# A change to a kernel

A Trainium2 kernel in raw Bass. Each change is traced through the code before it is run; then its result is given, and at the end why.

## The inputs

From the reference program:

~~~python
D_MODEL = 1024
BATCH = 1
SEQ = 1024
DEPTH = 2
CTX_LEN = 256
GRID_W = 64
NORM_EPS = 1e-6
MLSTM_WIDTH = 512
MLSTM_HEADS = 4
MLSTM_HEAD_DIM = MLSTM_WIDTH // MLSTM_HEADS
MLSTM_CHUNK = 64
RWKV_WIDTH = 512
RWKV_HEAD_DIM = 64
RWKV_HEADS = RWKV_WIDTH // RWKV_HEAD_DIM
RWKV_DECAY_LORA = 64
RWKV_ICLR_LORA = 64
RWKV_LN_EPS = 64e-5
HGRN_WIDTH = 512
HGRN_HEADS = 4
HGRN_CHUNK = 32
HYENA_WIDTH = 512
HYENA_BANDS = 16
HYENA_POS_DIM = 1 + 2 * HYENA_BANDS
HYENA_FILTER_HIDDEN = 64
HYENA_SIN_FREQ = 1.0
HYENA_FAST_DECAY = 0.3
HYENA_SLOW_DECAY = 1.5
HYENA_TARGET = 1e-2
HYENA_MOD_SHIFT = 0.05
EVEN_SPLITS = (MLSTM_WIDTH,) * 5 + (4 * MLSTM_HEADS,) + (RWKV_WIDTH,) * 4 + (2 * RWKV_DECAY_LORA, 2 * RWKV_ICLR_LORA)
EVEN_IN = sum(EVEN_SPLITS)
ODD_SPLITS = (HGRN_WIDTH,) * 5 + (HYENA_WIDTH,) * 4
ODD_IN = sum(ODD_SPLITS)
MIX_WIDTH_EVEN = MLSTM_WIDTH + RWKV_WIDTH
MIX_WIDTH_ODD = HGRN_WIDTH + HYENA_WIDTH
kernel_name = 'hybrid_mlstm_rwkv7_hgrn2_hyena_dit'
~~~

The reference program's inputs, by name, type and shape:

~~~text
x: float32 [1, 1024, 1024]
c: float32 [1, 1024]
ctx: float32 [1, 256, 1024]
c_ctx: float32 [1024]
l0_norm_g: float32 [1024]
l0_mod_w: float32 [1024, 3072]
l0_mod_b: float32 [3072]
l0_w_in: float32 [1024, 4880]
l0_w_out: float32 [1024, 1024]
l0_mlstm_conv_w: float32 [3, 1024]
l0_mlstm_gate_b: float32 [16]
l0_mlstm_norm_g: float32 [512]
l0_rwkv_mu: float32 [3, 512]
l0_rwkv_w0: float32 [2, 512]
l0_rwkv_w_up: float32 [2, 64, 512]
l0_rwkv_a0: float32 [2, 512]
l0_rwkv_a_up: float32 [2, 64, 512]
l0_rwkv_k_k: float32 [512]
l0_rwkv_k_a: float32 [512]
l0_rwkv_r_k: float32 [8, 64]
l0_rwkv_ln_w: float32 [512]
l0_rwkv_ln_b: float32 [512]
hgrn_lower_bounds: float32 [2, 512]
l1_norm_g: float32 [1024]
l1_mod_w: float32 [1024, 3072]
l1_mod_b: float32 [3072]
l1_w_in: float32 [1024, 4608]
l1_w_out: float32 [1024, 1024]
l1_hgrn_norm_g: float32 [512]
l1_hyena_short_w: float32 [3, 1536]
l1_hyena_short_b: float32 [1536]
l1_hyena_w1: float32 [33, 64]
l1_hyena_b1: float32 [64]
l1_hyena_w2: float32 [64, 64]
l1_hyena_b2: float32 [64]
l1_hyena_w3: float32 [64, 1024]
l1_hyena_bias: float32 [512]
final_norm_g: float32 [1024]
~~~

## The kernel

This version passes the check below. Parts that the changes do not touch are left out, as marked.

~~~python
from contextlib import ExitStack
import numpy as np
import concourse.bass as bass
from concourse import mybir
F32 = mybir.dt.float32
U32 = mybir.dt.uint32
ALU = mybir.AluOpType
ACT = mybir.ActivationFunctionType
AX = mybir.AxisListType
P = 128
D = 1024
KT = D // P
CTX, LAT = 256, 1024
TOK = CTX + LAT
TILES = TOK // P
CTX_TILES = CTX // P
W = 512
WT = W // P
GRID_W = 64
GRID_H = LAT // GRID_W
EPS = 1e-6
GROUPS = ((0, 256), (256, 512), (768, 512))
BANK = 512
M_HEADS, M_CHUNK = 4, 128
R_HEADS, R_DIM, R_CHUNK = 8, 64, 64
R_LN_EPS = 64e-5
GATE_ROWS = 36
def columns(spec):
    at, where = 0, {}
# ... lines 30 to 56 left out
            r = d * M_HEADS + h
            a[32 * d + h, 2 * P + r * P:2 * P + (r + 1) * P] = 1
    return a
class Program:
    SEMAPHORES_KEPT_FREE = 40
    def __init__(self, nc, ctx, dram):
        self.nc, self.ctx, self.dram = nc, ctx, dram
        scratch = lambda name, shape: nc.dram_tensor(f"scratch_{name}", shape, F32).ap()
        self.scratch = {"mix": scratch("mix", [KT, P, TOK]), "spill": scratch("spill", [4, WT, P, TOK]),
# ... lines 66 to 72 stand in the diff
        self.psum = ctx.enter_context(nc.psum_tensor("psum", [P, 8, BANK], F32))
        self.consts = self.keep("consts", [P, N_CONSTS])
        self.params = self.keep("params", [P, N_PARAMS])
        self.silu = self.keep("silu", [P, KT, 2])
    def keep(self, name, shape, dtype=F32):
        return self.ctx.enter_context(self.nc.sbuf_tensor(name, shape, dtype))
    def begin_stage(self):
        self.stages += 1
        if self.free < self.SEMAPHORES_KEPT_FREE:
# ... lines 82 to 89 left out
    def semaphores(self, name, n):
        return [self.semaphore(f"{name}{i}") for i in range(n)]
    def const(self, name, rows=P):
        at, width = CONSTS[name]
        return self.consts[0:rows, at:at + width]
    def param(self, name, i, rows=P):
        at = PARAMS[name][0] + i
        return self.params[0:rows, at:at + 1]
# ... lines 98 to 106 left out
def stage_modulated_norm(p, x, hT, ahead):
    nc = p.nc
    SLOTS, GROUPS_OF_ROWS, LATE_TILES = 4, 4, 3
    MOD, TURNED = 0, 6
    p.begin_stage()
    weight_loaded = p.semaphores("mod_weight_loaded", SLOTS)
# ... lines 113 to 120 left out
    x_loaded = p.semaphores("norm_x_loaded", SLOTS)
# ... lines 122 to 126 left out
    turned = p.semaphore("norm_turned")
# ... lines 128 to 135 left out
    with ExitStack() as local:
        sb = lambda name, shape: local.enter_context(nc.sbuf_tensor(name, shape, F32))
        weight = sb("mod_weight", [P, SLOTS, 2 * D])
        silu = p.silu
        bias, rows = sb("mod_bias", [P, BANK]), sb("mod_rows", [P, BANK])
# ... lines 141 to 144 left out
        with nc.Block() as block:
            @block.sync
            def _(sp):
                def load_x(i):
                    if i >= SLOTS:
                        sp.wait_ge(turned, i - SLOTS + 1)
                    sp.dma_start(xt[:, i % SLOTS, :], x(i)).then_inc(x_loaded[i % SLOTS], 16)
                def load_weight(k):
                    if k >= SLOTS:
                        sp.wait_ge(products_ready, k - SLOTS + 1)
                    sp.dma_start(weight[:, k % SLOTS, :], mod_w[:, k, 0:2 * D]).then_inc(weight_loaded[k % SLOTS], 16)
# ... lines 156 to 165 left out
                sp.dma_start(ahead, p.dram["l0_w_in"].rearrange("(k p) n -> p k n", p=P)[:, :, 0:W]).then_inc(ahead_loaded, 16)
                sp.wait_ge(ahead_loaded, 16)
            @block.tensor
            def _(pe):
                def shift_and_scale(k):
                    pe.wait_ge(weight_loaded[k % SLOTS], 16 * (k // SLOTS + 1))
                    for g in range(GROUPS_OF_ROWS):
                        last = nc.tensor.matmul(p.psum[group_rows(g), MOD, :], silu[:, k, :], weight[:, k % SLOTS, g * BANK:(g + 1) * BANK],
                                                start=(k == 0), stop=(k == KT - 1))
                    last.then_inc(products_ready, 1)
                def turn(i):
# ... lines 177 to 182 left out
                    last.then_inc(turned, 1)
# ... lines 184 to 214 left out
            def _(dve):
# ... lines 216 to 224 left out
                def copy(i):
                    dve.wait_ge(turned, i + 1)
# ... lines 227 to 235 left out
                nc.vector.memset(rows[:, :], 0.0).then_inc(cleared, 1)
# ... lines 237 to 249 left out
                cols = p.psum[:, MOD + 1, :].rearrange("p (c m) -> p c m", m=P)
# ... lines 251 to 269 left out
def stage_project(p, name, hT, w_dram, jobs, finish={}, silu={}, store={}, loads=(), save=None, lower={}, ahead=None, gate=None):
    nc = p.nc
    SLOTS = 2
    BANKS = 7 if gate else 8
# ... lines 274 to 278 left out
    gate_weight_loaded = p.semaphores("project_gate_weight_loaded", GATE_SLOTS)
# ... lines 280 to 285 left out
    stored = p.semaphores("project_stored", WT)
    side_loaded = p.semaphore("project_side_loaded")
    saved = p.semaphore("project_saved")
    weight_loaded = p.semaphores("project_weight_loaded", SLOTS)
    products_ready = p.semaphore("project_products_ready")
    copied = p.semaphore("project_copied")
    w_view = w_dram.rearrange("(k p) n -> p k n", p=P)
# ... lines 293 to 312 left out
    with ExitStack() as local:
        weight = local.enter_context(nc.sbuf_tensor(f"project_weight_{name}", [P, SLOTS, KT, W], F32))
        with nc.Block() as block:
            @block.sync
            def _(sp):
                for b, (col, width, *_) in enumerate(jobs):
# ... lines 319 to 325 left out
                    sp.dma_start(weight[:, slot, :, 0:width], src).then_inc(weight_loaded[slot], 16)
            @block.tensor
            def _(pe):
# ... lines 329 to 336 left out
                for b, job in enumerate(jobs):
                    slot = (b - early) % SLOTS
                    if b >= early:
                        pe.wait_ge(weight_loaded[slot], 16 * ((b - early) // SLOTS + 1))
                    for rows, n, operands, _ in units(job):
                        if u >= BANKS:
                            pe.wait_ge(copied, u - BANKS + 1)
# ... lines 344 to 394 left out
                                nc.vector.tensor_tensor(gate["rows"][group_rows(g), :], p.psum[group_rows(g), BANKS, :],
                                                        gate["bias"][group_rows(g), :], ALU.add).then_inc(gate_rows, 1)
            @block.gpsimd
            def _(pool):
                if gate:
# ... lines 400 to 403 left out
                    for k in range(KT):
                        if k >= GATE_SLOTS:
                            pool.wait_ge(gate_products, k - GATE_SLOTS + 1)
                        nc.gpsimd.dma_start(gate["weight"][:, k % GATE_SLOTS, :], mod_w[:, k, 2 * D:3 * D]).then_inc(gate_weight_loaded[k % GATE_SLOTS], 16)
                    for g in range(GATE_GROUPS):
                        pool.wait_ge(gate_rows, g + 1)
                        nc.gpsimd.dma_start(gate["dram"][:, g * BANK:(g + 1) * BANK], gate["rows"][group_rows(g), :]).then_inc(gate_stored, 16)
# ... lines 411 to 431 left out
def conv3(nc, then, dst, src, taps):
    before, here, after = taps
    then(nc.vector.tensor_scalar(dst, src, here, None, ALU.mult))
    for a, n in ((0, CTX), (CTX, LAT)):
# ... lines 436 to 447 left out
        last = p.nc.tensor.transpose(p.psum[:, bank, h * P:(h + 1) * P], y[:, t, h * P:(h + 1) * P], p.const("ident"))
# ... lines 449 to 458 left out
def stage_turn_back(p, y, tiles, scale, shift, factor, mix, first, offset=0, turn=turned_tile):
    nc = p.nc
    p.begin_stage()
    turned = p.semaphore("back_turned")
# ... lines 463 to 465 left out
    with ExitStack() as local:
        mixT = local.enter_context(nc.sbuf_tensor(f"back_mixT{first}_{len(tiles)}", [P, WT, TOK], F32))
        with nc.Block() as block:
            @block.tensor
            def _(pe):
                for i, t in enumerate(tiles):
                    if i >= 8:
                        pe.wait_ge(copied, WT * (i - 7))
                    turn(p, y, t, i % 8).then_inc(turned, 1)
            @block.scalar
            def _(act):
                for i, t in enumerate(tiles):
                    act.wait_ge(turned, i + 1)
# ... lines 479 to 483 left out
            def _(pool):
                if factor is not None:
                    for i, t in enumerate(tiles):
# ... lines 487 to 497 left out
R_CHUNKS = TOK // R_CHUNK
# ... lines 499 to 501 left out
M_IN = 5 * W + 4 * M_HEADS
R_MASKS = (4 + 1 + R_LEVELS + 1) * R_CHUNK
def const_rwkv():
    C = R_CHUNK
    s, t = np.arange(C)[:, None], np.arange(C)[None]
    out = []
    for d in range(2):
        before = (s < t) if d == 0 else (s > t)
        upto = (s <= t) if d == 0 else (s >= t)
        cols = [before, upto, upto, before, before.T]
        for n in range(R_LEVELS):
            added = before & ((s >> (n + 1)) == (t >> (n + 1))) & ((s >> n) != (t >> n))
            cols += [added]
        cols += [s == t]
        rows = np.tile(np.concatenate(cols, axis=1), (2, 1))
        pairs_of_tokens = before & ((s >> 1) == (t >> 1))
        for q in range(2):
            rows[q * C:(q + 1) * C, 3 * C * q:3 * C * q + C] = pairs_of_tokens
        out.append(rows)
# ... lines 521 to 530 left out
    made = p.semaphore("taps_made")
    at = PARAMS["r_mu"][0]
    with nc.Block() as block:
        @block.vector
        def _(dve):
            mu = p.params[:, at:at + 12]
            nc.vector.tensor_scalar(taps[:, 0, :], mu, 0.5, None, ALU.mult).then_inc(made, 1)
            nc.vector.tensor_scalar(taps[:, 1, :], mu, -1.0, 1.0, ALU.mult, ALU.add).then_inc(made, 1)
            mix_at = PARAMS["r_k_a"][0]
            nc.vector.tensor_scalar(mix_k[:, :], p.params[:, mix_at:mix_at + WT], -1.0, 1.0, ALU.mult, ALU.add).then_inc(made, 1)
# ... lines 541 to 555 stand in the diff
             for d, c in enumerate(pair)]
    N = len(steps)
# ... lines 558 to 564 stand in the diff
    col = lambda n, c, d: cols[:, n, c, 32 * d:32 * d + H]
    CONVERTED, GATED = 3 * WT, 4 * WT
    pieces = [M_IN + j * P for j in range(GATED)] + [M_IN + 4 * W, M_IN + 4 * W + P]
    units = [(q, g) for q in range(len(pieces)) for g in range(len(GROUPS))]
    passes = {256: 4, 512: 8}
    ends = np.cumsum([passes[GROUPS[g][1]] for _, g in units]).tolist()
    BEATS = GATE_BEATS + STEP_BEATS * N
    due = [4 * (m + 1) if m < GATE_BEATS else
           4 * GATE_BEATS + (ends[-1] - 4 * GATE_BEATS) * (m + 1 - GATE_BEATS) // (STEP_BEATS * N) for m in range(BEATS)]
    ends_in = [min(m for m in range(BEATS) if due[m] >= end) for end in ends]
    with ExitStack() as local:
        sb = lambda name, shape: local.enter_context(nc.sbuf_tensor("m_" + name, shape, F32))
        weight = sb("fill_weight", [P, PIECES, KT, P])
        raw, shifted = sb("fill_raw", [P, 2, TOK]), sb("fill_shifted", [P, TOK])
        carry, small = sb("carry", [R, TILES]), sb("small", [R, 3, TILES])
        junk = sb("junk", [P, P])
        rows_of = lambda a, n: a[0:R, n * TOK:(n + 1) * TOK]
# ... lines 582 to 588 left out
            a = work[:, place[0] - size:place[0]]
            if len(shape) == 2:
                return a.rearrange("p (h n) -> p h n", n=shape[1])
            return a.rearrange("p (b h n) -> p b h n", b=shape[0], n=shape[2])
        state, decayed, num = (part_of_work(2, H, P + 1) for _ in range(3))
        capped, weights, keys = (part_of_work(2, H, C) for _ in range(3))
        den = part_of_work(2, 3, H)
        chunked = lambda a: a.rearrange("r (c t) -> r c t", t=M_CHUNK)
        with nc.Block() as block:
# ... lines 598 to 607 stand in the diff
                def fill():
                    for f, (q, g) in enumerate(units):
                        at, width = GROUPS[g]
                        if g == 0:
                            pe.wait_ge(weight_loaded[q % PIECES], 16 * (q // PIECES + 1))
                        if f >= BANKS:
                            pe.wait_ge(sig["fill_copied"], f - BANKS + 1)
                        for k in range(KT):
                            last = nc.tensor.matmul(p.psum[:, FILL + f % BANKS, 0:width], weight[:, q % PIECES, k, :], hT[:, k, at:at + width],
# ... lines 617 to 622 left out
                def fill_to(beat):
                    while done[0] < due[beat]:
                        next(filling)
                        done[0] += 1
                def turn_gates():
                    pe.wait_ge(sig["exps_ready"], 4)
                    for n, row in enumerate((key_log, query_scale, peak, key_scale)):
                        for c in range(TILES):
                            last = nc.tensor.transpose(p.psum[:, n, c * R:(c + 1) * R], row[:, c * P:(c + 1) * P],
                                                       p.const("ident")[0:R, 0:R])
                        last.then_inc(sig["turned"], 1)
                    for r in range(2 * H):
# ... lines 635 to 655 stand in the diff
                def scores(i):
                    d, c = steps[i]
                    tokens = slice(c * C, (c + 1) * C)
                    if i:
                        pe.wait_ge(sig["weighted"], i)
                    for h in range(H):
                        last = nc.tensor.matmul(p.psum[:, SCORES, h * C:(h + 1) * C], kT[:, h, tokens], qT[:, h, tokens],
                                                start=True, stop=True)
                    last.then_inc(sig["scores_ready"], 1)
                def across(i):
                    d, c = steps[i]
# ... lines 667 to 669 left out
                    for h in range(H):
                        last = nc.tensor.matmul(head_of(SHARED, h), qT[:, h, c * C:(c + 1) * C], state[:, d, h, :], start=True, stop=True)
                    last.then_inc(sig["across_ready"], 1)
                def inside(i):
                    d, c = steps[i]
                    pe.wait_ge(sig["weighted"], i + 1)
                    if i:
                        pe.wait_ge(sig["summed"], i)
                    for h in range(H):
                        last = nc.tensor.matmul(head_of(INSIDE, h), weights[:, i % 2, h, :], v_aug[:, c, h, :], start=True, stop=True)
                    last.then_inc(sig["inside_ready"], 1)
                def update(i):
                    d, c = steps[i]
                    pe.wait_ge(sig["scaled"], i + 1)
                    for h in range(H):
# ... lines 685 to 694 stand in the diff
                    turn_keys(i)
# ... lines 696 to 703 stand in the diff
                    inside(i)
                    fill_to(beat + 4)
                    update(i)
                    fill_to(beat + 5)
                    beat += STEP_BEATS
            @block.scalar
            def _(act):
                copied = [0]
                def copy_fill(f):
                    q, g = units[f]
                    at, width = GROUPS[g]
# ... lines 715 to 721 left out
                    nc.scalar.activation(dst, p.psum[:, FILL + f % BANKS, 0:width],
                                         ACT.Tanh if q == GATED else ACT.Copy).then_inc(sig["fill_copied"], 1)
                    if g == len(GROUPS) - 1 and CONVERTED <= q < GATED:
                        act.wait_ge(sig["fill_copied"], f + 1)
                        nc.scalar.activation(raw[:, q % 2, :], raw[:, q % 2, :], ACT.Silu).then_inc(sig["opened"], 1)
                def copy_fills(beat):
                    while copied[0] < len(units) and ends_in[copied[0]] < beat:
                        copy_fill(copied[0])
                        copied[0] += 1
                def take_weights(i):
                    act.wait_ge(sig["capped"], H * (i + 1))
                    if i >= 2:
                        act.wait_ge(sig["inside_ready"], i - 1)
                    nc.scalar.activation(weights[:, i % 2], capped[:, i % 2], ACT.Exp).then_inc(sig["weights_exp"], 1)
                def scale_keys(i):
                    d, c = steps[i]
# ... lines 738 to 740 left out
                    for h in range(H):
                        nc.scalar.activation(keys[:, i % 2, h, :], turned_bank[:, h * P:(h + 1) * P], ACT.Copy,
                                             scale=cols[:, 3, c, 32 * d + h:32 * d + h + 1]).then_inc(sig["keys_ready"], 1)
                def decay_state(i):
                    d, c = steps[i]
# ... lines 746 to 756 left out
                        if squares_before(i) + h:
                            act.wait_ge(sig["squared"], squares_before(i) + h)
                        nc.scalar.activation(junk[:, :], y[:, c, h * P:(h + 1) * P], ACT.Square,
                                             accum_out=sums[:, c, h:h + 1]).then_inc(sig["squared"], 1)
                act.wait_ge(sig["biased"], 1)
                nc.scalar.activation(soft_t, gate_f, ACT.Abs).then_inc(sig["soft"], 1)
                act.wait_ge(sig["soft"], 1)
                nc.scalar.activation(soft_t, soft_t, ACT.Exp, scale=-1.0).then_inc(sig["soft"], 1)
                act.wait_ge(sig["soft"], 2)
# ... lines 766 to 772 stand in the diff
                beat = GATE_BEATS
                take_weights(0)
                for i in range(N):
                    copy_fills(beat)
                    copy_fills(beat + 1)
                    scale_keys(i)
                    copy_fills(beat + 2)
                    decay_state(i)
                    copy_fills(beat + 3)
                    if i + 1 < N:
# ... lines 783 to 787 left out
                    beat += STEP_BEATS
                copy_fills(beat)
                square(N - 1)
# ... lines 791 to 803 left out
            def _(dve):
# ... lines 805 to 813 left out
                def shift(q):
                    side, here = taps[:, 0, q:q + 1], taps[:, 1, q:q + 1]
                    dve.wait_ge(sig["fill_copied"], len(GROUPS) * (q + 1))
                    if q:
                        dve.wait_ge(sig["stored"], 16 * q)
                    conv3(nc, then_shift, shifted[:, :], raw[:, q % 2, :], [side, here, side]).then_inc(sig["converted"], 1)
                shifted_to = [0]
                def shift_ended(beat):
                    q = shifted_to[0]
                    if q < CONVERTED and ends_in[len(GROUPS) * (q + 1) - 1] < beat - 1:
                        shift(q)
# ... lines 825 to 836 stand in the diff
                    dve.wait_ge(sig["scores_ready"], i + 1)
                    dve.wait_ge(sig["weights_exp"], i + 1)
                    nc.vector.tensor_tensor(weights[:, b], weights[:, b], p.psum[:, SCORES, :].rearrange("p (h n) -> p h n", h=H),
                                            ALU.mult).then_inc(sig["weighted"], 1)
                def finish(i):
                    d, c = steps[i]
                    b = i % 2
                    four = num[:, b].rearrange("p (b h) n -> p b h n", b=2)
                    dve.wait_ge(sig["across_ready"], i + 1)
                    nc.vector.tensor_tensor(
                        four, two(SHARED), col(1, c, d).rearrange("p (b h) -> p b h", b=2).unsqueeze(3).broadcast_to([P, 2, 2, P + 1]),
                        ALU.mult).then_inc(sig["scaled"], 1)
                    dve.wait_ge(sig["scaled"], i + 1)
                    dve.wait_ge(sig["inside_ready"], i + 1)
                    nc.vector.tensor_tensor(four, four, two(INSIDE), ALU.add).then_inc(sig["summed"], 1)
                    dve.wait_ge(sig["summed"], i + 1)
# ... lines 853 to 856 left out
                    inv = den[:, b, 2, :].unsqueeze(2).broadcast_to([P, H, P])
# ... lines 858 to 863 left out
                def update_state(i):
                    d, c = steps[i]
                    dve.wait_ge(sig["update_ready"], i + 1)
                    dve.wait_ge(sig["state_decayed"], H * (i + 1))
                    nc.vector.tensor_tensor(
                        state[:, d].rearrange("p (b h) n -> p b h n", b=2),
                        decayed[:, d].rearrange("p (b h) n -> p b h n", b=2), two(SHARED), ALU.add).then_inc(sig["state_ready"], 1)
                fwd, bwd = slice(0, 32), slice(32, R)
# ... lines 872 to 874 left out
                then(nc.vector.tensor_scalar(gate_i, gate_i, p.param("gate_b_i", 0, R), None, ALU.add))
                nc.vector.tensor_scalar(gate_f, gate_f, p.param("gate_b_f", 0, R), None, ALU.add).then_inc(sig["biased"], 1)
                dve.wait_ge(sig["biased"], 1)
                dve.wait_ge(sig["soft"], 1)
                then(nc.vector.tensor_scalar(gate_f, gate_f, 0.0, None, ALU.min))
                dve.wait_ge(sig["soft"], 3)
# ... lines 881 to 900 left out
                wide = lambda a: a.unsqueeze(2).broadcast_to([R, TILES, M_CHUNK])
                then(nc.vector.tensor_tensor(query_log[:, :], decay, peak, ALU.subtract))
                then(nc.vector.tensor_tensor(key_log, gate_i, decay, ALU.subtract))
                then(nc.vector.tensor_tensor(chunked(query_scale), chunked(query_log[:, :]), wide(before), ALU.add))
                then(nc.vector.tensor_tensor(whole, whole, at_end, ALU.subtract))
                then(nc.vector.tensor_tensor(chunked(key_scale), chunked(key_log), wide(whole), ALU.add))
                nc.vector.tensor_tensor(carry[:, :], whole, before, ALU.add).then_inc(sig["logs_ready"], 1)
                shift(1)
                shifted_to[0] = 2
                for n in range(4):
                    dve.wait_ge(sig["turned"], n + 1)
                    nc.vector.tensor_copy(cols[:, n], p.psum[:, n, 0:TILES * R].rearrange("p (c r) -> p c r", r=R)).then_inc(sig["columns_copied"], 1)
                dve.wait_ge(sig["turned"], 5)
                nc.vector.tensor_copy(carry_wide[:, :, :], p.psum[:, 4, 0:8 * TILES].rearrange("p (r c) -> p r c", c=TILES)).then_inc(sig["columns_copied"], 1)
                dve.wait_ge(sig["columns_copied"], 5)
                nc.vector.memset(state, 0.0).then_inc(cleared, 1)
                cap_logs(0)
                beat = GATE_BEATS
                for i in range(N):
# ... lines 920 to 923 left out
                    if i + 1 < N:
                        cap_logs(i + 1)
                    finish(i)
                    beat += STEP_BEATS
                update_state(N - 1)
                while shifted_to[0] < CONVERTED:
                    shift_ended(BEATS + 2)
def mlstm_branch(p, free, hT, y, sums, taps, down, spill, gate_dram, ahead):
    nc = p.nc
    w_in = p.dram["l0_w_in"]
    with ExitStack() as local:
# ... lines 935 to 937 left out
        query_log = sb("m_query_log", [GATE_ROWS, TOK])
        masks = sb("m_masks", [P, 2 * P + 8 * P])
        cols = sb("m_cols", [P, 4, TILES, GATE_ROWS])
# ... lines 941 to 943 left out
        gate_i, gate_f = (work[0:GATE_ROWS, n * TOK:(n + 1) * TOK] for n in range(2))
        conv = lambda out, which: (lambda then, j: conv3(
            nc, then, out[:, j, :], raw[:, j, :], [p.param("conv_w", 8 * tap + WT * which + j) for tap in range(3)]))
        stage_project(p, "m", hT, w_in, [
            (0, W, ACT.Copy, raw, False, GROUPS), (W, W, ACT.Copy, raw, False, GROUPS),
# ... lines 949 to 959 left out
def stage_gate_and_prepare(p, hT, free, w_in, y, sums, mix, spill, bonus_dram, operands, down, up, mix_k, chunk_decay):
    nc = p.nc
    ITEMS, SLOTS, UNITS = 2 * R_PAIRS, 5, 2 * TILES
    END = ITEMS * SLOTS
    LAST = END + 6
    PROJECT, TURN, RING, SMALL = 0, 2, 3, 7
# ... lines 966 to 971 left out
    sig = {n: p.semaphore("gp_" + n) for n in names}
    chain = p.semaphore("dve_chain")
    o_loaded = p.semaphores("gp_o_loaded", 4)
    kr_loaded = p.semaphores("gp_kr_loaded", 2)
    queries_stored, keys_stored = p.semaphore("gp_queries_stored"), p.semaphore("gp_keys_stored")
    mix_stored = p.semaphores("gp_mix_stored", 2)
# ... lines 978 to 997 left out
    with ExitStack() as local:
        sb = lambda name, shape: local.enter_context(nc.sbuf_tensor(f"gp_{name}", shape, F32))
        weight = sb("weight", [P, 2, KT, W])
# ... lines 1001 to 1006 left out
        norms, inverse_rows, spread = sb("norms", [P, 3, 2 * TILES]), sb("inverse_rows", [2 * TILES, P]), sb("spread", [2 * TILES, TOK])
# ... lines 1008 to 1011 left out
        with nc.Block() as block:
            @block.sync
            def _(sp):
                w_view = w_in.rearrange("(k p) n -> p k n", p=P)
# ... lines 1016 to 1018 left out
                for i in range(4):
                    ks = slice(2 * i, 2 * i + 2)
                    sp.dma_start(weight[:, 0, ks, :], w_view[:, ks, 3 * W:4 * W]).then_inc(o_loaded[i], 16)
                sp.dma_start(r_in[:, :], spill[1, 0]).then_inc(sig["r_loaded"], 16)
                sp.dma_start(spread[:, :], p.dram["const_spread"]).then_inc(sig["spread_loaded"], 16)
                sp.dma_start(weight[:, 1, :, :], w_view[:, :, 4 * W:5 * W]).then_inc(sig["z_loaded"], 16)
# ... lines 1025 to 1035 left out
            def _(pe):
# ... lines 1037 to 1076 left out
                def spread_inverse(j):
                    if j == 0:
                        pe.wait_ge(sig["spread_loaded"], 16)
# ... lines 1080 to 1091 left out
                def turn(t):
# ... lines 1093 to 1097 left out
                    last.then_inc(sig["turned"], 1)
# ... lines 1099 to 1123 left out
            def _(act):
# ... lines 1125 to 1157 left out
                def take_exps(n):
                    act.wait_ge(sig["logs_summed"], n + 1)
                    nc.scalar.activation(log_w[:, :], log_w[:, :], ACT.Exp, scale=half_e).then_inc(sig["exps_ready"], 1)
                    nc.scalar.activation(grown[:, :], decay[:, :], ACT.Exp, scale=half_e).then_inc(sig["exps_ready"], 1)
                    act.wait_ge(sig["exps_ready"], 3 * n + 2)
                    nc.scalar.activation(decay[:, :], decay[:, :], ACT.Exp, scale=-half_e).then_inc(sig["exps_ready"], 1)
                def scale_turned(t):
                    act.wait_ge(sig["turned"], t + 1)
# ... lines 1166 to 1232 left out
            def _(dve):
# ... lines 1234 to 1265 left out
                def normalize_keys(j):
                    dve.wait_ge(sig["raw_keys_ready"], j + 1)
                    for g in range(len(GROUPS)):
                        dve.wait_ge(sig["ring_ready"], place["spread", j, g] + 1)
                        a = group(kk[:, j % 2, :], g)
                        nc.vector.tensor_tensor(a, a, ring_bank("spread", j, g), ALU.mult).then_inc(sig["spread_read"], 1)
                    dve.wait_ge(sig["spread_read"], ring[place["spread", j, 2]][4])
# ... lines 1273 to 1278 left out
                for s in range(LAST):
# ... lines 1280 to 1293 left out
                    if item and i == 2:
# ... lines 1295 to 1298 left out
                        dve.wait_ge(sig["exps_ready"], 3 * n + 3)
# ... lines 1300 to 1321 left out
def stage_rwkv_scan(p, arena, operands, v_dram, vT, chunk_decay, y, next_weights):
    nc = p.nc
    C, J = R_CHUNK, R_PAIRS
    HALF = J * C
    TOP = R_LEVELS - 1
    steps = [(d, c) for d in range(2) for c in scan_order(d, R_CHUNKS, CTX // R_CHUNK)]
    N = len(steps)
# ... lines 1329 to 1334 left out
    operands_loaded = p.semaphores("r_operands_loaded", SLOTS)
# ... lines 1336 to 1364 left out
    both = [(j, q) for j in range(J) for q in range(2)]
    with ExitStack() as local:
# ... lines 1367 to 1384 left out
        PAIR, KEYS, TURN, STRICT, CHAIN, OUT = 0, (2, 5), 3, 5, 6, 7
        bank = lambda b: p.psum[:, b, :]
        narrow = lambda a: a.rearrange("p (j n) -> p j n", n=C)
        paired = lambda a: a.rearrange("p (j n) -> p j n", n=P)
        at = lambda lane, j: slice((lane * J + j) * C, (lane * J + j + 1) * C)
# ... lines 1390 to 1396 left out
        with nc.Block() as block:
# ... lines 1398 to 1413 left out
            def _(pe):
# ... lines 1415 to 1435 left out
                def turn_keys(b):
                    for lane in range(2):
# ... lines 1438 to 1440 left out
                        if lane == 1:
                            pe.wait_ge(strict_read, min(2 * (b + 2), N))
# ... lines 1443 to 1446 left out
                def turn_v(b, lane):
# ... lines 1448 to 1451 left out
                    pe.wait_ge(products_read, min(4 * (b + 1) + 2 * lane, 2 * N))
# ... lines 1453 to 1566 left out
            def _(act):
# ... lines 1568 to 1590 left out
                def copy_y(b, lane):
                    if direction(b) == 0:
                        act.wait_ge(outputs_ready, 2 * b + lane + 1)
                        nc.scalar.copy(y[:, steps[2 * b + lane][1]], narrow(bank(OUT)[:, 0:HALF])).then_inc(y_copied, 1)
# ... lines 1595 to 1630 left out
            def _(dve):
# ... lines 1632 to 1671 left out
                def update_state(b, lane):
# ... lines 1673 to 1678 left out
                    nc.vector.tensor_tensor(
                        state[:, :, :], state[:, :, :], chunk_decay[:, d, :, c].unsqueeze(2).broadcast_to([P, J, C]), ALU.mult).then_inc(state_ready, 1)
# ... lines 1681 to 1726 left out
def stage_finish(p, y_chunks, bonus_dram, factor_dram, mix, weights, late, gate_dram, x, x_out, stored, next_gate_dram, hT):
    nc = p.nc
    H, SLOTS = R_HEADS, 3
    OUT, BONUS, BACK, NORM, MOD = 0, 4, 5, 6, 7
# ... lines 1731 to 1737 left out
    sig = {n: p.semaphore("fin_" + n) for n in names}
    chain = p.semaphore("dve_chain")
    rows_loaded = p.semaphores("fin_rows_loaded", KT)
    bonus_loaded, factor_loaded, mix_loaded, x_loaded = (p.semaphores(f"fin_{n}_loaded", SLOTS) for n in ("bonus", "factor", "mix", "x"))
    gate_weight_loaded = p.semaphores("fin_gate_weight_loaded", GATE_SLOTS)
# ... lines 1743 to 1750 left out
    with ExitStack() as local:
        sb = lambda name, shape: local.enter_context(nc.sbuf_tensor("fin_" + name, shape, F32))
        weight = sb("weight", [P, KT, D])
# ... lines 1754 to 1758 left out
        bias, rows = sb("bias", [P, 2, BANK]), sb("rows", [P, BANK])
# ... lines 1760 to 1775 left out
        with nc.Block() as block:
            @block.sync
            def _(sp):
# ... lines 1779 to 1786 left out
                def load_weight(k):
                    sp.dma_start(weight[:, k, :], p.dram["l0_w_out"][k * P:(k + 1) * P, :]).then_inc(rows_loaded[k], 16)
# ... lines 1789 to 1807 left out
                for t in range(SLOTS, TILES):
# ... lines 1809 to 1814 left out
                    sp.wait_ge(sig["summed"], t - SLOTS + 1)
# ... lines 1816 to 1908 left out
            def _(act):
# ... lines 1910 to 1933 left out
                def square_rows(t):
                    act.wait_ge(sig["summed"], t + 1)
# ... lines 1936 to 1953 left out
            def _(pool):
# ... lines 1955 to 1963 left out
                def store(t):
                    pool.wait_ge(sig["summed"], t + 1)
# ... lines 1966 to 1977 left out
                for g in range(GATE_GROUPS):
                    pool.wait_ge(sig["gate_rows"], g + 1)
                    nc.gpsimd.dma_start(next_gate_dram[:, g * BANK:(g + 1) * BANK], rows[group_rows(g), :]).then_inc(sig["gate_stored"], 16)
# ... lines 1981 to 1984 left out
            def _(dve):
# ... lines 1986 to 2008 left out
                def finish_rows(t):
# ... lines 2010 to 2017 left out
                    nc.vector.tensor_tensor(out, out, xt[:, t % SLOTS, :], ALU.add).then_inc(sig["summed"], 1)
# ... lines 2019 to 2040 left out
                cols = p.psum[:, MOD, :].rearrange("p (c m) -> p c m", m=P)
                for g in range(2):
                    k4 = slice(WT * g, WT * (g + 1))
                    nc.vector.tensor_copy(shift[:, k4, :], cols[:, :, group_rows(g)]).then_inc(sig["scale_ready"], 1)
# ... lines 2045 to 2090 left out
def stage_output(p, layer, arena, mix, gate_dram, x, tiles, x_out, stored, final_gain=None):
    nc = p.nc
    p.begin_stage()
    rows_loaded = p.semaphores("out_rows_loaded", KT)
    loaded = p.semaphore("out_loaded")
    x_loaded = p.semaphores("out_x_loaded", 2)
    products_ready = p.semaphore("out_products_ready")
    gated = p.semaphore("out_gated")
    summed = p.semaphore("out_summed")
# ... lines 2100 to 2104 left out
    at = tiles[0] * P
    with ExitStack() as local:
        sb = lambda name, shape: local.enter_context(nc.sbuf_tensor(f"out_{name}{layer}", shape, F32))
        weight = sb("weight", [P, KT, D])
# ... lines 2109 to 2116 left out
        with nc.Block() as block:
            @block.sync
            def _(sp):
                for k in range(KT):
                    sp.dma_start(mixT[:, k, at:TOK], mix[k, :, at:TOK]).then_inc(rows_loaded[k], 16)
                    sp.dma_start(weight[:, k, :], p.dram[f"l{layer}_w_out"][k * P:(k + 1) * P, :]).then_inc(rows_loaded[k], 16)
# ... lines 2123 to 2156 left out
            def _(act):
                if final_gain is not None:
                    for i in range(len(tiles)):
                        act.wait_ge(summed, i + 1)
# ... lines 2161 to 2167 left out
            def _(dve):
# ... lines 2169 to 2174 left out
                for i, t in enumerate(tiles):
# ... lines 2176 to 2184 left out
                    nc.vector.tensor_tensor(out, out, xt[:, i % 2, :], ALU.add).then_inc(summed, 1)
# ... lines 2186 to 2197 left out
        before = (s < t) if d == 0 else (s > t)
# ... lines 2199 to 2202 left out
def stage_hgrn(p, arena, hT, w_dram, mix):
    nc = p.nc
    H, C, L = G_HEADS, G_CHUNK, G_LEVELS
    SLOTS, RING, BANKS, PIECES = TILES, 3, 3, 5
# ... lines 2207 to 2212 left out
    sig = {n: p.semaphore("g_" + n) for n in names}
# ... lines 2214 to 2219 left out
    weight_loaded = p.semaphores("g_weight_loaded", PIECES)
    pieces = (("gate0", 2 * W), ("q", 0), ("gate1", 3 * W), ("v", W), ("z", 4 * W))
# ... lines 2222 to 2228 left out
        before = total
# ... lines 2230 to 2251 left out
    ends_in = lambda f: min(s for s in due if due[s] >= fills[f][3])
# ... lines 2253 to 2255 left out
    SCORES, KEYS, OUT, FILL = 0, 3, 4, 5
    free = arena[:, KT * TOK:]
    level = lambda w, n: free[:, ((L * w + n) % RING) * LAT:][:, 0:LAT]
    at = RING * LAT
# ... lines 2260 to 2273 left out
    with ExitStack() as local:
        sb = lambda name, shape: local.enter_context(nc.sbuf_tensor(f"g_{name}", shape, F32))
        weight = sb("weight", [P, PIECES, KT, P])
# ... lines 2277 to 2291 left out
        with nc.Block() as block:
            @block.sync
            def _(sp):
                w_view = w_dram.rearrange("(k p) n -> p k n", p=P)
                for n, (name, head) in enumerate(in_order):
# ... lines 2297 to 2301 left out
                    sp.dma_start(weight[:, slot_of[name]], w_view[:, :, col:col + P]).then_inc(weight_loaded[slot_of[name]], 16)
# ... lines 2303 to 2309 left out
            def _(pe):
                done = [0]
                def fill():
                    for f, (name, head, part, _) in enumerate(fills):
                        if f >= BANKS:
                            pe.wait_ge(sig["fill_copied"], f - BANKS + 1)
# ... lines 2316 to 2324 left out
                        if f == first_of[name, head]:
                            pe.wait_ge(weight_loaded[slot_of[name]], 16 * (head + 1))
# ... lines 2327 to 2349 left out
                def scores(w, n, g):
                    h, d = units[w]
                    m = group(w, n, g)
                    if g == 0 and n < L:
                        pe.wait_ge(sig["scaled"], (L + 2) * w + n + 1)
# ... lines 2355 to 2367 left out
                    last.then_inc(sig["scores_ready"], 1)
                fill_to(due[LEAD])
                for s in range(LAST):
# ... lines 2371 to 2374 left out
                    if scan:
                        h, d = units[u]
                        c = scan_order(d, TILES, CTX_TILES)[i]
                        if i == 0:
                            pe.wait_ge(sig["scaled"], (L + 2) * (u + 1))
# ... lines 2380 to 2564 left out
                        nc.vector.tensor_tensor(queried, queried, query, ALU.mult).then_inc(sig["scaled"], 1)
                    elif i == L:
                        nc.vector.tensor_tensor(k_decayed(w), k_decayed(w), k[:, w % 2, :], ALU.mult).then_inc(sig["scaled"], 1)
                    else:
                        nc.vector.tensor_tensor(q_decayed(w), q_decayed(w), q[:, h % 2, :], ALU.mult).then_inc(sig["scaled"], 1)
# ... lines 2570 to 2689 left out
        before, here, after = (p.param("short_w", 3 * WT * tap + n) for tap in range(3))
# ... lines 2691 to 2693 left out
        last = nc.vector.scalar_tensor_tensor(o[:, 0:LAT - 1], r[:, 1:LAT], after, o[:, 0:LAT - 1], ALU.mult, ALU.add)
# ... lines 2695 to 2699 left out
def stage_hyena_inputs(p, hT, w_in, raw, uT, x0T, x1T, token_sums, hidden, w3, sums, differences, magnitudes):
# ... lines 2701 to 2707 left out
    PAIRS, UNITS, PRODUCTS, EVICTIONS, BANKS, FILTER = 2 * WT, 4, 7, 7, 6, 6
# ... lines 2709 to 2715 left out
    w_view = w_in.rearrange("(k p) n -> p k n", p=P)
    p.begin_stage()
    first_loaded = p.semaphores("y_first_loaded", 2)
    weight_loaded = p.semaphores("y_weight_loaded", 2)
# ... lines 2720 to 2736 left out
    summed = p.semaphore("f_summed")
# ... lines 2738 to 2742 left out
    bank = lambda made: p.psum[:, made % BANKS, :]
    tokens = lambda half, g: hT[:, HALF * half:HALF * (half + 1), CTX + g * BANK:CTX + (g + 1) * BANK]
    with ExitStack() as local:
        sb = lambda name, shape: local.enter_context(nc.sbuf_tensor(f"yf_{name}", shape, F32))
        weight = sb("weight", [P, 2, KT, 2 * P])
# ... lines 2748 to 2981 left out
def stage_turn_u(p, uT, u_tok, x0T, zT):
    nc = p.nc
    p.begin_stage()
    turned = p.semaphore("turn_turned")
# ... lines 2986 to 3003 left out
def stage_transforms(p, u_tok, sums, differences, magnitudes, uT, x0T, coefficients, work, spectra, mix):
# ... lines 3005 to 3018 left out
    biased = p.semaphore("t_biased")
# ... lines 3020 to 3180 left out
def grid_columns(a):
    columns_per_tile = P // GRID_H
    def rows(t):
# ... lines 3184 to 3202 left out
def host_arrays(inputs):
# ... lines 3204 to 3207 left out
    def rows(v, n=P):
# ... lines 3209 to 3260 left out
~~~

## The check

Each version is built for the chip and then run in the instruction-level simulator with its race detector on. The run must end, and the outputs must be finite and agree with the reference within bounds. A version can fail by a data race, a semaphore race, a deadlock, NaN or inf, wrong values, a read of memory that it has not written, or a refusal by the build. The simulator fills memory that was never written with NaN and refuses most reads of bytes that still belong to an earlier tile. The race detector takes semaphore waits and drains, with what follows from them, as order. Queue order serves between TensorE's matmuls and transposes, except in the row-tile case below; on another engine it does not order a compute instruction's write after an earlier compute instruction's read, whatever the distance. It also counts as data races, when nothing orders them, two engines on one PSUM bank and 32-partition quadrant, reads included; two matmuls from different row tiles of one tiling mode into one bank and quadrant; and two Pool instructions in which different Q7 cores both read or both write the same 16 partitions, the cores being counted from each operand's start partition. A wait on an engine's compute instruction covers its earlier compute instructions. Most reads of SBUF or PSUM bytes last written under another tensor's name are refused, padding included.

## Change 1, to the kernel above

~~~diff
--- before.py
+++ after.py
@@ -66,7 +66,7 @@
                         "bonus": scratch("bonus", [WT, P, TOK]),
                         "operands": scratch("operands", [2, R_CHUNKS, P, 2, R_PAIRS, 2, R_CHUNK]),
                         "gate": scratch("gate", [2, P, 2, D]), "x1": scratch("x1", [TOK, D]),
-                        "z": scratch("z", [P, LAT // P, W])}
+                        "z": scratch("z", [P, LAT // P, W]), "query_log": scratch("query_log", [GATE_ROWS, TOK])}
         self.stages, self.in_use, self.free = 0, [], 144
         self.x1_stored = [nc.alloc_semaphore(name=f"x1_stored{i}") for i in range(2)]
         self.out_stored = [nc.alloc_semaphore(name=f"out_stored{i}") for i in range(2)]
@@ -541,15 +541,16 @@
 def stage_mlstm(p, hT, w_in, qT, kT, v_aug, work, query_log, masks, cols, carry_wide, y, sums, taps, down, spill):
     nc = p.nc
     H, C, R = M_HEADS, M_CHUNK, GATE_ROWS
-    BANKS, PIECES, GATE_BEATS, STEP_BEATS = 2, 4, 14, 6
+    BANKS, PIECES, GATE_BEATS, STEP_BEATS = 2, 4, 18, 6
     p.begin_stage()
-    names = ("biased", "soft", "logs_ready", "exps_ready", "turned", "columns_copied",
-             "spread_ready", "scores_ready", "capped", "weights_exp", "weighted", "inside_ready", "across_ready", "scaled", "summed",
+    names = ("biased", "soft", "logs_ready", "exps_ready", "turned", "columns_copied", "logs_stored",
+             "scores_ready", "capped", "weights_exp", "weighted", "inside_ready", "across_ready", "scaled", "summed",
              "keys_turned", "keys_ready", "update_ready", "state_decayed", "state_ready", "y_ready", "squared",
              "fill_ready", "fill_copied", "converted", "opened", "stored")
     sig = {n: p.semaphore("m_" + n) for n in names}
     chain, shift_chain = p.semaphore("dve_chain"), p.semaphore("m_shift_chain")
     cleared = p.semaphore("m_cleared")
+    spread_loaded = p.semaphores("m_spread_loaded", 2)
     weight_loaded = p.semaphores("m_weight_loaded", PIECES)
     z_stored = p.semaphores("m_z_stored", 2)
     steps = [(d, c) for pair in zip(scan_order(0, TILES, CTX_TILES), scan_order(1, TILES, CTX_TILES))
@@ -558,7 +559,9 @@
     second = {i: c for i, (d, c) in enumerate(steps) if any(cc == c for _, cc in steps[:i])}
     squares_before = lambda i: H * sum(1 for other in second if other < i)
     caps, sel = masks[:, 0:2 * P], masks[:, 2 * P:]
-    LOGS, SCORES, INSIDE, SHARED, FILL = 0, 1, (2, 4), (4, 6), 6
+    stored_logs = p.scratch["query_log"]
+    spread = lambda i: sel[:, (i % 2) * H * C:(i % 2 + 1) * H * C].rearrange("p (h n) -> p h n", h=H)
+    SCORES, INSIDE, SHARED, FILL = 1, (2, 4), (4, 6), 6
     two = lambda banks: p.psum[:, banks[0]:banks[1], 0:2 * (P + 1)].rearrange("p b (h n) -> p b h n", h=2)
     head_of = lambda banks, h: p.psum[:, banks[0] + h // 2, (h % 2) * (P + 1):(h % 2 + 1) * (P + 1)]
     turned_bank = p.psum[:, SHARED[0], :]
@@ -598,10 +601,33 @@
             @block.sync
             def _(sp):
                 w_view = w_in.rearrange("(k p) n -> p k n", p=P)
-                for q, at in enumerate(pieces):
+                def load_piece(q):
                     if q >= PIECES:
                         sp.wait_ge(sig["fill_ready"], len(GROUPS) * (q - PIECES + 1))
-                    sp.dma_start(weight[:, q % PIECES], w_view[:, :, at:at + P]).then_inc(weight_loaded[q % PIECES], 16)
+                    sp.dma_start(weight[:, q % PIECES], w_view[:, :, pieces[q]:pieces[q] + P]).then_inc(weight_loaded[q % PIECES], 16)
+                def load_spread(i):
+                    d, c = steps[i]
+                    if i >= 2:
+                        sp.wait_ge(sig["capped"], H * (i - 1))
+                    rows = stored_logs[32 * d:32 * d + H, c * C:(c + 1) * C]
+                    sp.dma_start(spread(i), rows.unsqueeze(0).broadcast_to([P, H, C])).then_inc(spread_loaded[i % 2], 16)
+                piece_due = [0 if q < PIECES else ends_in[len(GROUPS) * (q - PIECES + 1) - 1] for q in range(len(pieces))]
+                spread_due = [GATE_BEATS + STEP_BEATS * (i - 3) + 4 for i in range(N)]
+                q = 0
+                while q < len(pieces) and piece_due[q] < GATE_BEATS - 9:
+                    load_piece(q)
+                    q += 1
+                sp.wait_ge(sig["logs_ready"], 1)
+                sp.dma_start(stored_logs, query_log[:, :]).then_inc(sig["logs_stored"], 16)
+                sp.wait_ge(sig["logs_stored"], 16)
+                sp.wait_ge(sig["turned"], 5)
+                for i in range(N):
+                    while i >= 2 and q < len(pieces) and piece_due[q] <= spread_due[i]:
+                        load_piece(q)
+                        q += 1
+                    load_spread(i)
+                for last in range(q, len(pieces)):
+                    load_piece(last)
             @block.tensor
             def _(pe):
                 done = [0]
@@ -635,21 +661,12 @@
                         last = nc.tensor.matmul(p.psum[:, 4, r * TILES:(r + 1) * TILES], sel[0:R, r * P:(r + 1) * P], carry[:, :],
                                                 start=True, stop=True)
                     last.then_inc(sig["turned"], 1)
-                def spread_logs(i):
-                    d, c = steps[i]
-                    if i:
-                        pe.wait_ge(sig["capped"], H * i)
-                    else:
-                        pe.wait_ge(sig["columns_copied"], 5)
-                    for h in range(H):
-                        r = d * H + h
-                        last = nc.tensor.matmul(p.psum[:, LOGS, h * C:(h + 1) * C], sel[0:R, r * P:(r + 1) * P],
-                                                query_log[:, c * C:(c + 1) * C], start=True, stop=True)
-                    last.then_inc(sig["spread_ready"], 1)
                 def turn_keys(i):
                     d, c = steps[i]
                     if i:
                         pe.wait_ge(sig["state_ready"], i)
+                    else:
+                        pe.wait_ge(sig["columns_copied"], 5)
                     for h in range(H):
                         last = nc.tensor.transpose(turned_bank[:, h * P:(h + 1) * P], kT[:, h, c * C:(c + 1) * C], p.const("ident"))
                     last.then_inc(sig["keys_turned"], 1)
@@ -685,10 +702,8 @@
                         last = nc.tensor.matmul(head_of(SHARED, h), keys[:, i % 2, h, :], v_aug[:, c, h, :], start=True, stop=True)
                     last.then_inc(sig["update_ready"], 1)
                 for m in range(GATE_BEATS):
-                    if m == GATE_BEATS - 4:
+                    if m == GATE_BEATS - 8:
                         turn_gates()
-                    if m == GATE_BEATS - 1:
-                        spread_logs(0)
                     fill_to(m)
                 beat = GATE_BEATS
                 for i in range(N):
@@ -696,8 +711,6 @@
                     fill_to(beat)
                     scores(i)
                     fill_to(beat + 1)
-                    if i + 1 < N:
-                        spread_logs(i + 1)
                     fill_to(beat + 2)
                     across(i)
                     fill_to(beat + 3)
@@ -766,7 +779,7 @@
                 nc.scalar.activation(soft_t, soft_t, ACT.Ln, bias=1.0).then_inc(sig["soft"], 1)
                 for m in range(GATE_BEATS):
                     copy_fills(m)
-                    if m == GATE_BEATS - 6:
+                    if m == GATE_BEATS - 10:
                         act.wait_ge(sig["logs_ready"], 1)
                         for row, sign in ((query_scale, 1.0), (peak, -1.0), (key_scale, 1.0), (carry[:, :], 1.0)):
                             nc.scalar.activation(row, row, ACT.Exp, scale=sign).then_inc(sig["exps_ready"], 1)
@@ -825,12 +838,12 @@
                         shifted_to[0] += 1
                 def cap_logs(i):
                     d, c = steps[i]
-                    dve.wait_ge(sig["spread_ready"], i + 1)
+                    dve.wait_ge(spread_loaded[i % 2], 16 * (i // 2 + 1))
                     if i >= 2:
                         dve.wait_ge(sig["weights_exp"], i - 1)
                     for h in range(H):
                         nc.vector.scalar_tensor_tensor(
-                            capped[:, i % 2, h, :], p.psum[:, LOGS, h * C:(h + 1) * C], cols[:, 0, c, 32 * d + h:32 * d + h + 1],
+                            capped[:, i % 2, h, :], spread(i)[:, h, :], cols[:, 0, c, 32 * d + h:32 * d + h + 1],
                             caps[:, d * P:(d + 1) * P], ALU.add, ALU.min).then_inc(sig["capped"], 1)
                 def weigh(i):
                     b = i % 2
~~~

### Trace

1. The diff, hunk by hunk.
- `Program.scratch` gains DRAM `query_log`, [36, 1280].
- `stage_mlstm`: `GATE_BEATS` goes 14 to 18. `spread_ready` leaves; `logs_stored` and two `spread_loaded` semaphores arrive.
- `LOGS` (PSUM bank 0) leaves. `spread(i)` is one of two [128, 4, 128] slots in `sel`, 512 columns each of 1024.
- SP: `load_piece` and `load_spread` are interleaved, with a store of `query_log` between.
- PE: `spread_logs` is removed; `turn_keys(0)` gains the wait `columns_copied` 5; `turn_gates` sits at `GATE_BEATS - 8`.
- ACT: the exps sit at `GATE_BEATS - 10`.
- DVE: `cap_logs` waits for `spread_loaded` and reads `spread(i)`.

2. Values. The old matmul picked row 32d+h of `query_log` with a one-hot `sel` and laid it at column h*C on all partitions. The new source is `stored_logs[32*d:32*d+H, c*C:(c+1)*C]`, broadcast to [P, H, C]. Rows 0..3 or 32..35 of 36 are in bounds, and the destination order (h, n) is the same. All 36 rows were already matmul operands, so the gap rows had to be written. The DVE instruction takes two SBUF tensors and an SBUF scalar, all starting at partition 0: legal, and no quadrant mismatch.

3. Is `query_log` complete when stored? DVE writes it before `carry ... then_inc(sig["logs_ready"], 1)`, and SP waits for that; the wait covers earlier DVE work. The exps rewrite `query_scale, peak, key_scale, carry`, none of which is `query_log`. For DRAM write then read, the Trainium skill (DMA: Bandwidth & Descriptors) says the same queue gives no order and only the full completion count does. `sp.wait_ge(sig["logs_stored"], 16)` supplies it.

4. Does the first spread overwrite `sel` while PE still reads it? `turn_gates` reads `sel` for the carry matmuls, whose last one raises `turned` to 5. SP waits `turned` 5 before any spread. `caps` lies in columns 0..255, outside both slots. The removed function was the only other printed reader of `sel`.

5. Slot reuse. Load i=2 waits `capped` 4*(1)=4, so step 0's four reads are done. Load 11 waits 40: steps 0..9. Load 19 waits 72: steps 0..17. DVE's wait is 16 for i=0,1, 32 for i=2,3, and 160 for i=18,19. Load i+2 is issued only after `capped` of step i, hence after DVE passed the wait for load i; no two loads in flight share a semaphore.

6. The beats. 18 pieces make 54 units and 360 passes, N=20, BEATS=138. `due` is 4(m+1) up to 72 at m=17, then 72 + floor(2.4(m-17)). `turn_gates` stays at m=10 and the exps at m=8, as before. Piece ends are beats 4, 9, 14, 21, 29, 37, 46, 54, 62, 71, 79, 87, 96, 104 for pieces 0..13, and these are the dues of pieces 4..17.

7. Can SP starve PE before the gates turn? The first loop takes dues below 9: pieces 0..4. PE reaches m=10 after 40 passes, which need only pieces 0 and 1. Unit 5 needs `fill_copied` 4, and unit 3 (end beat 5) is copied by ACT before m=8. So `exps_ready` and `turned` 5 come without piece 5.

8. Can a piece wait block a spread it depends on? `spread_due[i]` is 6i+4, which is step i-3 at offset 4. Before spread 2 (16): pieces 5 and 6, dues 9 and 14, both in the gate phase. Before spread 3 (22): piece 7, due 21. Spread 7 (46) takes piece 10, due exactly 46; that beat follows `inside(4)`, which needs `weighted` of step 4 and thus spread 4. Spread 17 (106) takes piece 17, due 104, in step 14. ACT's copies at such a beat require at most `take_weights` of step i-2, whose spread was issued earlier. No cycle there.

9. The reverse: can a spread wait starve a fill? Piece 5 follows spreads 0 and 1, which wait for nothing of `capped`, and is needed from pass 101, beat 30. Piece 10 follows spread 6, which waits for `capped` of step 4, made by DVE in step 3; piece 10 is first needed at pass 201, about beat 72, step 9. Piece 17 follows spread 16, `capped` of step 14; it is needed near pass 341, beat 130. No starvation.

10. Does the new alignment upset the copies? Unit f waits for the copy of f-2. The shortest unit between is 4 passes, so f starts at least two beats after f-2 ended, and ACT copies it one beat threshold after the end, or at the next step's start. That start follows `take_weights`, which needs a cap made before `finish` and, from step 2 on, `inside_ready` of an earlier step. `shift` of piece q falls within about 7 beats of its end, while the copy of the first unit of piece q+2 falls about 11 beats after. For pieces 2 and 3 that gives DVE steps 0 and 1 against ACT copies of units 12 and 15 (ends 22 and 31). The exact waits in `copy_fill` are left out.

11. Waits lost with `spread_logs`. First, `columns_copied` 5 protected banks 0..4 read by DVE; `turn_keys(0)` now holds it and precedes `scores(0)`, `inside(0)` and `across(0)`. Banks 6 and 7 are the only ones written between.

12. Second, `spread_logs(1)` waited `capped` 4 before `across(0)`, incidentally covering `memset(state)`. Does `across(0)` still follow the memset? Its wait lines are left out. It overwrites the bank that ACT reads in `scale_keys(0)`, so it must be ordered after `keys_ready`. ACT reached those after `take_weights(0)` waited `capped` 4, which follows the memset; the chain carries it, beside the `cleared` semaphore. Later steps have `turn_keys(i)` on `state_ready`.

13. Third, DVE lost `spread_ready`. Its write to `capped` is guarded by `weights_exp` i-1; reuse of `work` rows is guarded by DVE's own wait for `turned` 5. Nothing else printed leaned on it.

14. Semaphores: 27 names, two chains, `cleared`, 2 spreads, 4 weights, 2 z stores make 38, within the 40 kept free. SBUF does not grow. The broadcast source in DRAM with a zero step is permitted (a source may repeat); 512-byte runs stay far below any descriptor limit.

15. Weighing. The riskiest access is the DMA into `sel` over its one-hot masks, closed by `sp.wait_ge(sig["turned"], 5)` and the `capped` wait; next is the SP order, which steps 7 to 9 find acyclic. The remaining doubt is in omitted wait lines of `across` and `copy_fill`. The forecast is that the version passes.

Verdict before the run: it passes the check (chance of passing: 88 in 100).

### Result

The version passed the check. It also gave the right result on a Trainium2 chip.

## Why change 1 passed

A near version failed with a data race:

~~~text
PsumBankConflict: PSUM bank conflict (core 0): PE WRITE(psum) and the earlier DVE READ(psum) both use PSUM bank 4, partitions 0-31, and nothing orders them: the earlier instruction is DVE instruction #163 and engine PE is only synchronized with DVE instructions through #153.
Prior Instruction I-2863 : DVE TensorCopy wait:S[m_turned_5]>=5 out=[dt.float32@m_carry_wide_set:[[80, 128], [1, 80]]] in=[dt.float32@psum_set+2048:[[4096, 128], [1, 80]]]  update:S[m_columns_copied_5]++1
[cut]
~~~

From that version to this one:

~~~diff
--- before.py
+++ after.py
@@ -666,4 +666,6 @@
                     if i:
                         pe.wait_ge(sig["state_ready"], i)
+                    else:
+                        pe.wait_ge(sig["columns_copied"], 5)
                     for h in range(H):
                         last = nc.tensor.transpose(turned_bank[:, h * P:(h + 1) * P], kT[:, h, c * C:(c + 1) * C], p.const("ident"))
~~~

The change removes `spread_logs`. Its `i == 0` branch held `pe.wait_ge(sig["columns_copied"], 5)`, and in the kernel before the change that call ran at `GATE_BEATS - 1`, ahead of every step. The same wait therefore also protected bank 4. The last matmuls of `turn_gates` write `p.psum[:, 4, ...]`, DVE copies that bank into `carry_wide` after `turned` 5, and `turn_keys(0)` then writes `turned_bank`, which is `SHARED[0]`, bank 4.

The near version lacks only the `else` branch. Its message names exactly that pair: `DVE TensorCopy wait:S[m_turned_5]>=5` into `m_carry_wide`, reading `psum_set+2048`, against a PE write to bank 4. PE was synchronized with DVE only through #153, while the copy is #163.

With the branch restored, five increments cover the four `cols` copies and this one. PE reaches `scores(0)`, `inside(0)` and `across(0)` only afterwards. The message supplies the failing pair. The Trainium skill's PSUM page supplies the rule: two engines on one bank and quadrant must be ordered by a semaphore.

The DMA over the one-hot masks is held separately by `sp.wait_ge(sig["turned"], 5)`, after PE's last read of `sel` in `turn_gates`.

The trace in hindsight. The forecast was right. Step 11 decided it: it listed the wait that left with `spread_logs` and found it again in `turn_keys(0)`, which the near version's message confirms. Step 4 closed the overwrite of `sel`, and steps 7 to 9 the order of loads on SP.

Step 9 is false in "about beat 72, step 9". Pass 201 is due by beat 71, since 72 + 288*54//120 = 201, and beats 66 to 71 are step 8. Its conclusion stands, because `capped` of step 4 is made in step 3.

Steps 10 and 12 rested partly on left-out waits of `copy_fill` and `across`. The pass settles that the checker found them ordered.

To carry over. When a PE block is removed, list each wait in it and every PSUM bank that wait kept from later PE writes, then find the same wait before the first remaining write to each bank.
